# Two-layer conditioned transformer: convolution, attention, feed-forward, differential attention and routed experts

A Trainium2 kernel in Tile, and a series of changes to it. Each change is traced through the code, then its result is given.

The kernel takes four 128-row tiles of `x` and `ctx` through a first layer of convolution, attention and gated feed-forward, then those of `x` through a second layer of differential attention, whose keys and values come from all four, and eight routed experts. `Stream` brings weights into raw slots by DMA from the SP queue, and ScalarE and VectorE split the halves fetched with `get` into a `hi` and a `lo` part, mostly multiplied by `mm3` in three products. With `order` None the stream loads on demand and logs the order of use; with an order it prefetches by it. PSUM is shared by tags of four `mm`, two `tr`, one `av` and one `ad` bank. Generators such as `ada` are advanced in small steps between other work, and the second attention is laid out in `plan` by beat, where `beat` runs the entries flagged `frees` first.

## The inputs

The reference program's inputs, by name, type and shape:

~~~text
x: float32 [1, 256, 1024]
c: float32 [1, 1024]
ctx: float32 [1, 256, 1024]
c_ctx: float32 [1024]
ada_w: float32 [2, 1024, 6144]
ada_b: float32 [2, 6144]
norm1_g: float32 [2, 1024]
norm2_g: float32 [2, 1024]
ev_w_in: float32 [1, 1024, 1792]
ev_conv_w: float32 [1, 31, 512]
ev_ln_g: float32 [1, 512]
ev_ln_b: float32 [1, 512]
ev_q_norm_g: float32 [1, 64]
ev_k_norm_g: float32 [1, 64]
ev_w_out: float32 [1, 1024, 1024]
ev_ffn_wg: float32 [1, 1024, 3584]
ev_ffn_wu: float32 [1, 1024, 3584]
ev_ffn_wd: float32 [1, 3584, 1024]
od_w_in: float32 [1, 1024, 3072]
od_lam: float32 [1, 4, 64]
od_subln_g: float32 [1, 128]
od_w_out: float32 [1, 1024, 1024]
od_router_w: float32 [1, 1024, 8]
od_moe_wg: float32 [1, 8, 1024, 3584]
od_moe_wu: float32 [1, 8, 1024, 3584]
od_moe_wd: float32 [1, 8, 3584, 1024]
final_norm_g: float32 [1024]
~~~

## The kernel

This version passes the check below. Parts that the changes do not touch are left out, as marked.

~~~python
import math
from contextlib import ExitStack
import numpy as np
import concourse.bass as bass
import concourse.tile as tile
from concourse import mybir
from concourse.masks import make_identity
F32 = mybir.dt.float32
F32R = mybir.dt.float32r
I32 = mybir.dt.int32
AF = mybir.ActivationFunctionType
OP = mybir.AluOpType
AX = mybir.AxisListType
D = 1024
F = 3584
NE = 8
LAM_INIT = 0.8 - 0.6 * float(np.exp(-0.3))
class Stream:
    def __init__(self, nc, pool, source, order, raw):
        self.nc, self.pool, self.source = nc, pool, source
        self.rawfree = list(raw)
        self.log = []
        self.order = order
        self.tiles, self.left, self.parts = {}, {}, {}
        self.free = [(f"whi{i}", f"wlo{i}") for i in range(4)]
        self.home = set(self.free)
# ... lines 27 to 29 left out
        self.born = {}
        if order is not None:
            self.dmas = list(dict.fromkeys(r[1] for r in order))
            self.splits = [r[1:] for r in order if r[0] == "s"]
            self.next_dma = self.next_split = 0
    def start(self):
        if self.order is not None:
            self.pump()
    def more(self, tags):
        self.free += tags
        self.home |= set(tags)
    def fewer(self, tags):
        self.home -= set(tags)
        self.free = [t for t in self.free if t in self.home]
    def more_raw(self, slots):
        self.rawfree += slots
        self.start()
    def load(self, key):
        t = self.rawfree.pop(0)
        src = self.source(key)
        self.nc.sync.dma_start(t.rearrange("p (a b) -> p a b", a=src.shape[1]), src)
        self.tiles[key] = t
        self.born[key] = self.ticks
        self.left[key] = 2
    def pump(self):
        while self.next_dma < len(self.dmas):
            if not self.rawfree:
                break
            self.load(self.dmas[self.next_dma])
            self.next_dma += 1
    def used(self, key, n=1):
        self.left[key] -= n
        if self.left[key] == 0:
            self.rawfree.append(self.tiles[key])
        if self.order is not None:
            self.pump()
    def raw(self, key):
        self.log.append(("n", key))
        if self.order is None and key not in self.tiles:
            self.load(key)
        assert key in self.tiles, key
        return self.tiles[key]
    def split(self, key, half):
        assert key in self.tiles, key
        assert self.free, key
        src = self.tiles[key][:, half * 1024:(half + 1) * 1024]
        tags = self.free.pop(0)
        hi = self.pool.tile([128, 1024], F32R, name="whi", tag=tags[0], bufs=1)
        lo = self.pool.tile([128, 1024], F32R, name="wlo", tag=tags[1], bufs=1)
        self.nc.scalar.copy(hi, src)
        self.parts[key, half] = (hi, lo)
        self.slot[key, half] = tags
        self.pending.append((key, src, hi, lo))
    def low(self):
        while self.pending:
            key, src, hi, lo = self.pending.pop(0)
            self.nc.vector.tensor_tensor(lo, src, hi.bitcast(F32), op=OP.subtract)
            self.used(key)
    def step(self, n=1):
        if self.order is None:
            return
        self.low()
        self.ticks += 1
        while n > 0 and self.free and self.next_split < len(self.splits):
            key, half = self.splits[self.next_split]
            if key not in self.tiles or self.ticks - self.born[key] < self.lag:
                return
            self.split(key, half)
            self.next_split += 1
            n -= 1
    def get(self, key, half):
        self.log.append(("s", key, half))
        if self.order is None:
            if key not in self.tiles:
                self.load(key)
            self.split(key, half)
# ... lines 106 to 116 left out
    def done(self, key, *halves):
        for h in halves:
            self.parts.pop((key, h))
            tags = self.slot.pop((key, h))
            if tags in self.home:
                self.free.append(tags)
def build(nc, tc, a, out, order, dbg=None, stop=None):
    ctx = ExitStack()
    pool = ctx.enter_context(tc.tile_pool(name="sb", bufs=1))
    psum = ctx.enter_context(tc.tile_pool(name="ps", bufs=1, space=bass.MemoryType.PSUM))
    ctx.enter_context(tc.manual_schedule())
    def T(shape, name, dt=F32, tag=None, bufs=1):
        return pool.tile(shape, dt, name=name, tag=tag or name, bufs=bufs)
    PB = {"mm": 4, "tr": 2, "av": 1, "ad": 1}
    def PS(tag, shape=None):
        t = psum.tile([128, 512], F32, name=tag, tag=tag, bufs=PB[tag])
        return t
    def W(name="w", n=512):
        t = pool.tile([128, 512], F32, name=name, tag="w", bufs=3)
        return t[:, :n]
    def SM(n, name="sm", dt=F32):
        return pool.tile([128, n], dt, name=name, tag=f"sm{n}_{dt}", bufs=12)
    dump = (lambda n, t: dbg(n, t)) if dbg else (lambda n, t: None)
    mm = nc.tensor.matmul
    def mm3(o, L, R, first, last):
        mm(o, L[0], R[0], start=first, stop=False)
        mm(o, L[0], R[1], start=False, stop=False)
        mm(o, L[1], R[0], start=False, stop=last)
    def parts(hi, lo, src):
        nc.scalar.copy(hi, src)
        nc.vector.tensor_tensor(lo, src, hi.bitcast(F32), op=OP.subtract)
    kview = lambda ap, n: ap.rearrange("(k p) n -> p k n", p=128)
    def source(key):
        kind = key[0]
        if kind == "ada":
            w, c, kk, width = a["ada_w"][key[1]], key[2], 8, 256
            return w[:, c * 256:(c + 1) * 256].rearrange("(k p) n -> p k n", p=128)
        if kind == "win":
            w = a["ev_w_in"][0]
            if key[1] == 3:
                return w[:, 1536:1792].rearrange("(k p) n -> p k n", p=128)
            return w[key[2] * 512:(key[2] + 1) * 512, key[1] * 512:(key[1] + 1) * 512].rearrange(
                "(k p) n -> p k n", p=128)
        if kind == "wout":
            w = a["ev_w_out"][0] if key[1] == 0 else a["od_w_out"][0]
            return w[key[3] * 512:(key[3] + 1) * 512, key[2] * 512:(key[2] + 1) * 512].rearrange(
                "(k p) n -> p k n", p=128)
        if kind in ("fg", "fu"):
            w = a["ev_ffn_wg" if kind == "fg" else "ev_ffn_wu"][0]
            return w[:, key[1] * 256:(key[1] + 1) * 256].rearrange("(k p) n -> p k n", p=128)
        if kind == "fd":
            return a["ev_ffn_wd"][0][key[1] * 256:(key[1] + 1) * 256, :].rearrange("(k p) n -> p k n", p=128)
        if kind == "odin":
            c0 = key[1] * 1024 + key[2] * 256
            return a["od_w_in"][0][:, c0:c0 + 256].rearrange("(k p) n -> p k n", p=128)
        e, c, i = key[1:]
        if kind in ("g", "u"):
            w = a["od_moe_wg" if kind == "g" else "od_moe_wu"][0][e]
            return w[i * 512:(i + 1) * 512, c * 512:(c + 1) * 512].rearrange("(k p) n -> p k n", p=128)
        r = c * 512 + i * 256
        return a["od_moe_wd"][0][e][r:r + 256, :].rearrange("(k p) n -> p k n", p=128)
# ... lines 178 to 182 left out
    X = [T([128, 1024], f"x{t}") for t in range(4)]
    def load_x(t):
        nc.sync.dma_start(X[t], a["x" if t < 2 else "ctx"][0, (t % 2) * 128:(t % 2) * 128 + 128])
# ... lines 186 to 202 left out
    rw = T([128, 8, 8], "rw")
    def bc(t, src, n):
        nc.scalar.dma_start(t, bass.AP(tensor=src.tensor, offset=src.offset, ap=[[0, 128], [1, n]]))
    def late_inputs():
# ... lines 207 to 212 left out
    U = cst[:, 0:128]
# ... lines 214 to 220 left out
    def tr(o, i):
        nc.tensor.transpose(o, i, ident[:i.shape[0], :i.shape[0]])
# ... lines 223 to 238 left out
    mod = {}
    def ada_half(l, m, half, native, tag="ad", evac="ad", ahead=True):
        if half == 0:
            mod[l, m] = T([128, 8, 2], f"mod{l}{m}")
        t = mod[l, m]
        ps = PS(tag)
        for cb in range(2):
            key = ("ada", l, m * 4 + half * 2 + cb)
            o = ps[:, cb * 256:cb * 256 + 256]
            if native:
                r = ws.raw(key).rearrange("p (k n) -> p k n", k=8)
                for k in range(8):
                    mm(o[0:2], s32[:, k, :], r[:, k, :], start=k == 0, stop=k == 7)
                    if k == 3:
                        yield
                ws.used(key, 2)
                yield
            else:
                for h in range(2):
                    un = [x.rearrange("p (k n) -> p k n", k=4) for x in ws.get(key, h)]
                    for k in range(4):
                        for q in range(2):
                            mm(o, s4[:, h * 4 + k, :], un[q][:, k, :], start=h == 0 and k == 0 and q == 0,
                               stop=h == 1 and k == 3 and q == 1)
                    ws.done(key, h)
                    if ahead:
                        ws.step()
                    yield
        nr = 2 if native else 4
        row = W("row")
        nc.scalar.copy(row[0:nr], ps[0:nr])
        yield
        ps = PS(evac)
        for j in range(4):
            tr(ps[:, j * nr:(j + 1) * nr], row[0:nr, j * 128:(j + 1) * 128])
        yield
        j0 = half * 4
        b0 = l * 48 + m * 8 + j0
        bias = prmT[:, b0:b0 + 4].unsqueeze(2).to_broadcast([128, 4, 2])
        if native:
            nc.vector.tensor_tensor(t[:, j0:j0 + 4], ps[:, 0:8].rearrange("p (j s) -> p j s", j=4), bias, op=OP.add)
        else:
            nc.vector.tensor_reduce(t[:, j0:j0 + 4], ps[:, 0:16].rearrange("p (j h s) -> p j s h", j=4, h=2),
                                    op=OP.add, axis=AX.X)
            nc.vector.tensor_tensor(t[:, j0:j0 + 4], t[:, j0:j0 + 4], bias, op=OP.add)
        yield
    def ada(l, m, native):
        for half in range(2):
            yield from ada_half(l, m, half, native)
    def run(g, n=10 ** 9):
        for _ in range(n):
            try:
                next(g)
            except StopIteration:
                return False
        return True
    def norm_cols(l, which):
        g = prmT[:, 96 + 16 * which + 8 * l:96 + 16 * which + 8 * l + 8].unsqueeze(2).to_broadcast([128, 8, 2])
        A = T([128, 8, 2], f"nA{l}{which}")
        nc.vector.scalar_tensor_tensor(A, mod[l, 1 + 3 * which], 1.0, g, op0=OP.add, op1=OP.mult)
        return A, mod[l, 3 * which]
    def gates(l, m, ns, g):
        for s in range(ns):
            for h in range(2):
                p = PS("tr")
                for j in range(4):
                    c = mod[l, m][:, h * 4 + j, s:s + 1]
                    mm(p[:, j * 128:(j + 1) * 128], c.to_broadcast([128, 128]), ident, start=True, stop=True)
                nc.scalar.copy(g[s][:, h * 512:(h + 1) * 512], p)
                yield
    def powm(src, n, scale, eps):
        v = SM(n, "v")
        nc.vector.tensor_scalar(v, src, scale, eps, op0=OP.mult, op1=OP.add)
        r = SM(n, "r")
        nc.gpsimd.tensor_tensor(r, v, mhalf[:, :n], op=OP.pow)
        return r
    def rms_rows(ts, xn):
        ss, rs = {}, {}
        n = len(ts)
        for i in range(n + 2):
            if i < n:
                ss[i] = SM(1, "ss")
                nc.scalar.activation(xn[i], X[ts[i]], AF.Square, accum_out=ss[i])
            if 1 <= i <= n:
                rs[i - 1] = powm(ss.pop(i - 1), 1, 1.0 / D, 1e-6)
            if i >= 2:
                nc.vector.tensor_scalar(xn[i - 2], X[ts[i - 2]], rs.pop(i - 2), None, op0=OP.mult)
            yield
    def xn_tiles(n):
        c = [T([128, 2, 1024], "xnA", tag="cA")] + ([T([128, 2, 1024], "xnB", tag="cB")] if n > 2 else [])
        return [c[i // 2][:, i % 2, :] for i in range(n)]
    def norm_T(xn, AB, hi, lo, dst=None, tags=("mm",)):
        A, B = AB
        n = len(xn)
        prev = None
        for k in range(8):
            p = PS(tags[k % len(tags)])
            for t in range(n):
                tr(p[:, t * 128:(t + 1) * 128], xn[t][:, k * 128:(k + 1) * 128])
            h = W("h", n * 128) if dst is None else dst[:, k]
            nc.scalar.activation(h[:, 0:256], p[:, 0:256], AF.Identity, scale=A[:, k, 0:1], bias=B[:, k, 0:1])
            if n > 2:
                nc.vector.tensor_scalar(h[:, 256:512], p[:, 256:512], A[:, k, 1:2], B[:, k, 1:2], op0=OP.mult,
                                        op1=OP.add)
            if hi is not None:
                if prev is not None:
                    parts(hi[:, k - 1, :], lo[:, k - 1, :], prev)
                prev = h
            yield
        if hi is not None:
            parts(hi[:, 7, :], lo[:, 7, :], prev)
    def norm_into(xn, AB, h, use):
        for k, _ in enumerate(norm_T(xn, AB, *h, tags=("tr", "tr", "av"))):
            ws.step()
            if k >= 2:
                use(k - 2)
        use(6)
        use(7)
    def new_h(name):
        return (T([128, 8, 512], name + "hi", F32R, tag="hThi"), T([128, 8, 512], name + "lo", F32R, tag="hTlo"))
    xn = xn_tiles(4)
    run(rms_rows(range(4), xn))
    hT = new_h("hT")
    scr4 = [T([128, 2, 512], f"scr{i}", tag=f"b{i}") for i in range(4)]
    scr = [scr4[k // 2][:, k % 2] for k in range(8)]
    A = T([128, 8, 2], "nA00")
    def scaled(k):
        p = [PS("mm") for _ in range(2)]
        for t in range(4):
            tr(p[t // 2][:, (t % 2) * 128:(t % 2) * 128 + 128], xn[t][:, k * 128:(k + 1) * 128])
        nc.scalar.activation(scr[k][:, 0:256], p[0][:, 0:256], AF.Copy, scale=A[:, k, 0:1])
        nc.vector.tensor_scalar(scr[k][:, 256:512], p[1][:, 0:256], A[:, k, 1:2], None, op0=OP.mult)
    last = None
    for i in range(4):
        m, half = 1 - i // 2, i % 2
        cur = ada_half(0, m, half, i == 3, ("ad", "av")[i % 2], "tr", i < 2)
        for j in range(4):
            run(cur, 1)
            if last is not None:
                run(last, 1)
            if i == 2 and j == 3:
                nc.vector.scalar_tensor_tensor(A, mod[0, 1], 1.0, prmT[:, 96:104].unsqueeze(2).to_broadcast([128, 8, 2]),
                                               op0=OP.add, op1=OP.mult)
                late_inputs()
            if i == 3:
                scaled(2 * j)
                scaled(2 * j + 1)
        last = cur
    run(last)
    ws.step()
    ws.low()
    B = mod[0, 0]
    for k in range(8):
        for s in range(2):
            c = slice(s * 256, s * 256 + 256)
            nc.scalar.activation(hT[0][:, k, c], scr[k][:, c], AF.Identity, bias=B[:, k, s:s + 1])
            nc.vector.scalar_tensor_tensor(hT[1][:, k, c], scr[k][:, c], B[:, k, s:s + 1],
                                           hT[0][:, k, c].bitcast(F32), op0=OP.add, op1=OP.subtract)
        ws.step()
    dump("hT0", hT[0].bitcast(F32))
    if stop == "norm1":
        ctx.close()
        return ws
    ypad = T([128, 4, 2, 286], "ypad", tag="cA")
    for j in range(4):
        nc.gpsimd.memset(ypad[:, j, :, 0:15], 0.0)
        nc.gpsimd.memset(ypad[:, j, :, 271:286], 0.0)
    cw = T([128, 4, 31], "cw")
    p = PS("tr")
    for j in range(4):
        tr(p[:, j * 128:j * 128 + 31], cwn[:, j * 128:(j + 1) * 128])
    nc.vector.tensor_copy(cw, p.rearrange("p (j w) -> p j w", j=4)[:, :, 0:31])
    a02 = ada(0, 2, False)
    def ag(col, banks):
        for i in range(4):
            un = [t.rearrange("p (k n) -> p k n", k=2) for t in ws.get(("win", col, i // 2), i % 2)]
            for kt in range(2):
                k = i * 2 + kt
                for j in range(4):
                    mm3(banks[j], [t[:, kt, j * 128:(j + 1) * 128] for t in un], [t[:, k, :] for t in hT],
                        k == 0, k == 7)
            ws.done(("win", col, i // 2), i % 2)
# ... lines 421 to 429 left out
    NP = 18
# ... lines 431 to 444 left out
    def conv_p():
        todo = [(j, w) for j in range(4) for w in range(31 - NP, 31)]
        prod = {}
        def product(i):
            j, w = todo[i]
            first = w == 31 - NP
            o = pool.tile([128, 512], F32, name="cp", tag="ptlo" if first else "pthi", bufs=2)
# ... lines 452 to 468 left out
    def conv_rest():
        while run(convg, 1):
            run(convp, 2)
    def conv(p, v):
        run(convp, p)
        run(convg, v)
# ... lines 475 to 490 left out
    CG = T([128, 2, 2, 64], "CG")
    SG = T([128, 2, 2, 64], "SG")
# ... lines 493 to 517 left out
    def kv_proj(t):
        o = bkv[t // 2][:, (t % 2) * 256:(t % 2) * 256 + 256]
        for k in range(8):
            mm3(o, [x[:, k, t * 128:(t + 1) * 128] for x in hT], [x[:, k % 4, :] for x in un[k // 4]], k == 0, k == 7)
    def heads(ap):
        return ap.rearrange("p (h d) -> p h d", d=64)
    def rope_or_gain(t, i, nh, src, r, dst, xq, tmp):
        nc.vector.tensor_tensor(heads(xq), heads(src), r.unsqueeze(2).to_broadcast([128, nh, 64]), op=OP.mult)
        if t < 2:
# ... lines 527 to 531 left out
    def kv_a(t):
        kv = bkv[t // 2][:, (t % 2) * 256:(t % 2) * 256 + 256]
        w = pool.tile([128, 512], F32, name="kw", tag="p", bufs=4)
# ... lines 535 to 555 left out
    def q_proj(t):
        for k in range(8):
            mm3(bq[t], [x[:, k, t * 128:(t + 1) * 128] for x in hT], [x[:, k % 2, :] for x in un[k // 2]],
                k == 0, k == 7)
    def q_a(t):
        sq = W("sq")
        nc.scalar.activation(sq, bq[t], AF.Square)
        ss = SM(8)
        nc.vector.tensor_reduce(ss, heads(sq), op=OP.add, axis=AX.X)
        qst[t] = powm(ss, 8, 1.0 / 64, 1e-6)
    def q_b(t):
        qr = T([128, 512], "qr", tag=f"x{t}")
        xq, tmp = W("qn"), W("qt")
        rope_or_gain(t, 0, 8, bq[t], qst.pop(t), qr, xq, tmp)
        qrs[t] = qr
# ... lines 571 to 575 left out
        def evac():
            for g in range(2):
                parts(qT[0][g][:, :, t * 128:(t + 1) * 128], qT[1][g][:, :, t * 128:(t + 1) * 128],
                      p[:, g * 256:(g + 1) * 256].rearrange("p (j n) -> p j n", j=2))
# ... lines 580 to 640 left out
    fillers = [ada(0, 4, True), ada(0, 3, True)]
    def fill(n):
        while n > 0 and fillers:
            if run(fillers[0], 1):
                n -= 1
            else:
                fillers.pop(0)
    def row_max(sc):
        mx = SM(1, "mx")
        nc.vector.tensor_reduce(mx, sc, op=OP.max, axis=AX.X)
        nm = SM(1, "nm")
        nc.vector.tensor_scalar(nm, mx, -0.125, None, op0=OP.mult)
        return nm
    def row_exp(sc, nm):
        pt = pool.tile([128, 512], F32, name="p", tag="p", bufs=4)[:, :sc.shape[1]]
        sm = SM(1, "sum")
        nc.scalar.activation(pt, sc, AF.Exp, bias=nm, scale=0.125, accum_out=sm)
        return pt, sm
# ... lines 659 to 667 left out
    def ev_max(i):
        st[i] = (st[i], row_max(st[i]))
    def ev_exp(i):
        st[i] = row_exp(*st[i])
    def ev_B(i):
        pt, sm = st[i]
        r = SM(1, "rc")
        nc.vector.reciprocal(r, sm)
        nc.vector.tensor_scalar(pt, pt, r, None, op0=OP.mult)
    def ev_C(i):
        pt, _ = st[i]
        p = PS("tr")[:, :pt.shape[1]]
        for b in range(pt.shape[1] // 128):
            tr(p[:, b * 128:(b + 1) * 128], pt[:, b * 128:(b + 1) * 128])
        st[i] = p
# ... lines 683 to 774 left out
    def residual(t, c0, c1, ps, g, eng=None):
        tmp = pool.tile([128, 512], F32, name="tmp", tag="p", bufs=4)
        nc.vector.tensor_tensor(tmp, ps, g[t // 2][:, c0:c1], op=OP.mult)
        (eng or nc.gpsimd).tensor_tensor(X[t][:, c0:c1], X[t][:, c0:c1], tmp, op=OP.add)
# ... lines 779 to 788 left out
    rr = rms_rows(range(4), xn)
    def w_out(half_, kk, t, bank, un, first, last):
        for kt in range(2):
            k = kk * 2 + kt
            mm3(bank, [x[:, k, t * 128:(t + 1) * 128] for x in cat], [x[:, kt, :] for x in un],
                first and kt == 0, last and kt == 1)
    def w_out_w(half_, kk):
        return [t.rearrange("p (k n) -> p k n", k=2) for t in ws.get(("wout", 0, half_, kk // 2), kk % 2)]
# ... lines 797 to 828 left out
    AB = norm_cols(0, 1)
# ... lines 830 to 833 left out
    def use(k):
        for j in range(2):
            mm3(first[j], [t[:, k % 4, j * 128:(j + 1) * 128] for t in un0[k // 4]], [t[:, k, :] for t in h2],
                k == 0, k == 7)
# ... lines 838 to 842 left out
    def ffn_chunk(c):
        b = {}
        hi = lo = None
        if c < 14:
            hi = pool.tile([128, 2, 512], F32R, name="hidhi", tag=f"b{c % 2}", bufs=1)
            lo = pool.tile([128, 2, 512], F32R, name="hidlo", tag=f"b{2 + c % 2}", bufs=1)
            hid[c] = (hi, lo)
            sg = {}
            for kind in ("fg", "fu"):
# ... lines 852 to 854 left out
                for j in range(2):
# ... lines 856 to 861 left out
                    if kind == "fg":
                        sg[j] = pool.tile([128, 512], F32, name="silu", tag=("pthi", "ptlo")[j], bufs=2)
# ... lines 864 to 872 left out
        if c >= 1:
# ... lines 874 to 876 left out
            for t in range(4):
                for o in range(2):
                    p = PS(("tr", "tr", "av")[i % 3])
                    for f in range(2):
                        mm3(p, [x[:, f, t * 128:(t + 1) * 128] for x in hl],
                            [x[:, o * 512:(o + 1) * 512] for x in un[f]], f == 0, f == 1)
                    residual(t, o * 512, o * 512 + 512, p, g, nc.vector if c == 14 else None)
                    i += 1
                    if i in (2, 4):
                        ws.step()
                    if i == 6 and c % 2:
                        fill(1)
                if c == 14:
                    run(rr, 1)
            ws.done(("fd", c - 1), 0, 1)
            ws.step(2)
    for c in range(15):
        if c == 13:
            ws.fewer(extra)
        if c == 14:
            xn = xn_tiles(4)
            rr = rms_rows(range(4), xn)
        ffn_chunk(c)
    fill(10 ** 6)
    for t in range(4):
        dump(f"x2_{t}", X[t])
    if stop == "ffn0":
        ctx.close()
        return ws
    run(rr)
    AB = norm_cols(1, 0)
    fillers += [ada(1, m, True) for m in (4, 3, 5)]
    fill(2)
    h3 = new_h("h3")
    turned = T([128, 2, 512], "turned", tag="s4")
    nlam = T([128, 1], "nlam")
    gl = T([128, 128], "gl")
    def lam():
        lamb = W("lamb", 256)
        bc(lamb, a["od_lam"], 256)
        bc(gl, a["od_subln_g"], 128)
# ... lines 918 to 922 left out
                                    lamb[:, 128 * i + 64:128 * i + 128], op=OP.mult)
        nc.vector.tensor_reduce(lr, lt.rearrange("p (i n) -> p i n", i=2), op=OP.add, axis=AX.X)
        le = SM(2, "le")
        nc.scalar.activation(le, lr, AF.Exp)
        nc.vector.tensor_tensor(nlam, le[:, 1:2], le[:, 0:1], op=OP.subtract)
        nc.vector.tensor_scalar(nlam, nlam, -LAM_INIT, None, op0=OP.add)
        nc.vector.tensor_scalar(gl, gl, 1.0 - LAM_INIT, None, op0=OP.mult)
        yield
    clock, plan = [0], {}
    def at(t, fn, frees=False):
        plan.setdefault(t, []).append((not frees, fn))
    def beat():
        for _, fn in sorted(plan.pop(clock[0], []), key=lambda e: e[0]):
            fn()
        clock[0] += 1
    q1 = lambda g: [qall[:, g % 2, i] for i in range(2)]
    k1, v1 = {}, {}
    nturn = [0]
    def rotate(g, w, t0, src, t):
        r = turned[:, nturn[0] % 2]
        nturn[0] += 1
        def first():
            if t0 == 0:
                tmp = W("rt")
                for i in range(2):
                    sl = slice(i * 256, i * 256 + 256)
                    rope(r[:, sl], src(i), ropc[:, 0, i], ropc[:, 1, i], 4, tmp[:, sl])
            else:
                nc.scalar.copy(r, src(None))
        hold = []
        def turn():
            p = PS("tr")
            hold.append(p)
            for h in range(2):
                for i in range(2):
                    tr(p[:, h * 256 + i * 128:h * 256 + i * 128 + 128], r[:, i * 256 + h * 128:i * 256 + h * 128 + 128])
        def last():
            pv = hold[0].rearrange("p (h n) -> p h n", h=2)
            if w == 0:
                parts(*[x.rearrange("p (h n) -> p h n", h=2) for x in q1(g)], pv)
            else:
                parts(*[x[:, :, t0 * 128:t0 * 128 + 256] for x in k1[g]], pv)
        d = 1 if t0 else 2
        at(t, first, True)
        at(t + d, turn)
        at(t + d + 1, last, True)
    def k_tiles(g):
        k1[g] = [T([128, 2, 512], f"k1{i}", F32R, tag=f"b{(g % 2) * 2 + i}") for i in range(2)]
    def v_tiles(g):
        v1[g] = [T([128, 4, 256], f"v1{i}", F32R, tag=f"b{4 + (g % 2) * 2 + i}") for i in range(2)]
    def proj_w(g, w):
        return [[t.rearrange("p (k n) -> p k n", k=4) for t in ws.get(("odin", w, g), h)] for h in range(2)]
    def proj_mm(o, un, t, k):
        mm3(o, [x[:, k, t * 128:(t + 1) * 128] for x in h3], [x[:, k % 4, :] for x in un[k // 4]], k == 0, k == 7)
    def proj1(g, skip=False):
        for w, nt in ((0, 2), (1, 4), (2, 4)):
            if skip and w == 0:
                continue
            lead = int(skip and w == 1)
            un = unk if lead else proj_w(g, w)
            for t in range(2 if lead else 0, nt):
                if t % 2 == 0:
                    b = PS("mm")
                for k in range(8):
                    proj_mm(b[:, (t % 2) * 256:(t % 2) * 256 + 256], un, t, k)
                if t == nt - 1:
                    ws.done(("odin", w, g), 0, 1)
                ws.step()
                if t % 2 == 1:
                    if w == 2:
                        if t == 1:
                            v_tiles(g)
                        at(clock[0] + 1, lambda g=g, t0=t - 1, b=b: parts(
                            *[x[:, t0:t0 + 2, :] for x in v1[g]], b.rearrange("p (t n) -> p t n", t=2)), True)
                    else:
                        if w == 1 and t == 1:
                            k_tiles(g)
                        rotate(g, w, t - 1, lambda i, b=b: b if i is None else b[:, i * 256:i * 256 + 256],
                               clock[0] + 1 + lead)
                yield
    st1 = {}
    units1 = [(g, h, t) for g in range(4) for t in range(2) for h in range(2)]
    def od_A(J):
        g, h, t = units1[J]
        st1[J] = []
        for c in range(2):
            rs = slice(c * 64, c * 64 + 64)
            sc = PS("mm")
            mm3(sc, [x[rs, h * 256 + t * 128:h * 256 + t * 128 + 128] for x in q1(g)], [x[rs, h, :] for x in k1[g]],
                True, True)
            st1[J].append(sc)
    def od_exp(J):
        nm = [row_max(sc) for sc in st1[J]]
        st1[J] = [row_exp(sc, m) for sc, m in zip(st1[J], nm)]
    def od_B(J):
# ... lines 1018 to 1021 left out
        nc.vector.tensor_tensor(r[:, 1:2], r[:, 1:2], nlam, op=OP.mult)
        nc.gpsimd.tensor_scalar(p0, p0, r[:, 0:1], 0.0, op0=OP.mult, op1=OP.add)
        st1[J] = (p0, p1, r)
    def od_B2(J):
        p0, p1, r = st1[J]
        nc.vector.scalar_tensor_tensor(p0, p1, r[:, 1:2], p0, op0=OP.mult, op1=OP.add)
        st1[J] = p0
    def od_C(J):
        p = PS("tr")
        for b in range(4):
            tr(p[:, b * 128:(b + 1) * 128], st1[J][:, b * 128:(b + 1) * 128])
        st1[J] = p
    def od_parts(J):
        hl = [pool.tile([128, 512], F32R, name="pt", tag=n, bufs=2) for n in ("pthi", "ptlo")]
        parts(*hl, st1[J])
        st1[J] = hl
    ob = {}
    def od_D(J):
        g, h, t = units1[J]
        hl = st1.pop(J)
        if J % 4 == 0:
            ob[0] = PS("av")
        o = ob[0][:, (J % 4) * 128:(J % 4) * 128 + 128]
        for b in range(4):
            mm3(o, [x[:, b * 128:(b + 1) * 128] for x in hl], [x[:, b, h * 128:(h + 1) * 128] for x in v1[g]],
                b == 0, b == 3)
    def od_norm(g):
        sq = W("osq")
        nc.scalar.activation(sq, ob[0], AF.Square)
        ss = SM(4, "oss")
        nc.vector.tensor_reduce(ss, sq.rearrange("p (j n) -> p j n", j=4), op=OP.add, axis=AX.X)
        ob["r"] = powm(ss, 4, 1.0 / 128, 1e-6)
    def od_gain(g):
        ob["on"] = on = W("on")
        for j in range(4):
            nc.vector.scalar_tensor_tensor(on[:, j * 128:(j + 1) * 128], ob[0][:, j * 128:(j + 1) * 128],
                                           ob["r"][:, j:j + 1], gl, op0=OP.mult, op1=OP.mult)
    def od_turn(g):
        ob["t"] = p = PS("tr")
        for j in range(4):
            _, h, t = units1[j]
            tr(p[:, h * 256 + t * 128:h * 256 + t * 128 + 128], ob["on"][:, j * 128:(j + 1) * 128])
    def od_out(g):
        h0 = g * 2
        parts(och[h0 // 4][:, h0 % 4:h0 % 4 + 2, :], ocl[:, h0:h0 + 2, :], ob["t"].rearrange("p (h n) -> p h n", h=2))
    def plan_att(g, t0, offs):
        for j in range(4):
            J, s = 4 * g + j, t0 + offs[j]
            for d, f in enumerate((od_A, od_exp, od_B, od_B2, od_C, od_parts, od_D)):
                at(s + d, lambda f=f, J=J: f(J), f in (od_exp, od_parts))
        for d, f in enumerate((od_norm, od_gain, od_turn, od_out)):
            at(s + 7 + d, lambda f=f, g=g: f(g), f in (od_gain, od_out))
    unq, unk = proj_w(0, 0), proj_w(0, 1)
    bank = [PS("mm") for _ in range(4)]
    def use(k):
        for i in range(2):
            proj_mm(bank[i][:, 0:256], unq, i, k)
            proj_mm(bank[2 + i][:, 0:256], unk, i, k)
    norm_into(xn, AB, h3, use)
    ws.done(("odin", 0, 0), 0, 1)
    qall = T([128, 2, 2, 512], "qall", F32R, tag="cA")
    ocl = T([128, 8, 256], "ocl", F32R, tag="cB")
    och = [T([128, 4, 256], f"och{i}", F32R, tag=f"x{2 + i}") for i in range(2)]
    k_tiles(0)
    rotate(0, 0, 0, lambda i: bank[i][:, 0:256], 0)
    rotate(0, 1, 0, lambda i: bank[2 + i][:, 0:256], 1)
    lm = lam()
    for g in range(4):
        plan_att(g, 10 * g + 5, (0, 2, 5, 7) if g < 3 else (0, 2, 4, 6))
    for g in range(4):
        pg = proj1(g, g == 0)
        while run(pg, 1):
            beat()
            if 1 <= clock[0] <= 3:
                run(lm, 1)
            if clock[0] % 2:
                fill(1)
    rawx = T([128, 2, 2048], "rawx", tag="hTlo")
    nc.gpsimd.memset(rawx[:, 0, 0:1], 0.0)
    ws.more_raw([rawx[:, i] for i in range(2)])
    gate = [T([128, 1024], "gate2b", tag="b0")]
    gg = gates(1, 2, 1, gate)
    bo = {}
    def w_out1(half_, i, ts, un=None):
        un = un or w_out1_w(half_, i)
        for t in ts:
            for kt in range(2):
                k = i * 2 + kt
                mm3(bo[half_, t], [och[k // 4][:, k % 4, t * 128:(t + 1) * 128], ocl[:, k, t * 128:(t + 1) * 128]],
                    [x[:, kt, :] for x in un], k == 0, k == 7)
    def w_out1_w(half_, i):
        return [t.rearrange("p (k n) -> p k n", k=2) for t in ws.get(("wout", 1, half_, i // 2), i % 2)]
    def w_done(half_, i):
        ws.done(("wout", 1, half_, i // 2), i % 2)
        ws.step()
    for t in range(2):
        bo[0, t] = PS("mm")
    early = iter(range(3))
    while plan:
        beat()
        fill(1)
        if clock[0] in (43, 45):
            run(gg, 1)
        if clock[0] >= 42 and clock[0] % 2 == 0:
            i = next(early, None)
            if i is not None:
                w_out1(0, i, range(2))
                w_done(0, i)
    run(gg)
    for i in early:
        w_out1(0, i, range(2))
        w_done(0, i)
    for i in range(2):
# ... lines 1135 to 1137 left out
    w_done(0, 3)
    xn = xn_tiles(2)
    rr = rms_rows(range(2), xn)
    uns = [w_out1_w(1, i) for i in range(4)]
    for t in range(2):
# ... lines 1143 to 1149 left out
                residual(u, 0, 512, bo[0, u], g)
        residual(t, 512, 1024, bo[1, t], g, nc.vector)
        run(rr, 1)
    for t in range(2):
        dump(f"x3_{t}", X[t])
    if stop == "mix1":
        ctx.close()
        return ws
    run(rr)
    fill(2)
    AB = norm_cols(1, 1)
    lg = PS("av")
    ht = T([128, 8, 256], "ht", tag="cB")
    for _ in norm_T(xn, AB, None, None, ht):
        pass
    nhl = T([128, 2, 2, 1024], "nhl", F32R, tag="hThi")
    for t in range(2):
        parts(nhl[:, 0, t], nhl[:, 1, t], xn[t])
    for t in range(2):
        for k in range(8):
            mm(lg[:, t * 8:t * 8 + 8], ht[:, k, t * 128:(t + 1) * 128], rw[:, k, :], start=k == 0, stop=k == 7)
    fill(4)
    L = T([128, 2, 8], "L")
    nc.vector.tensor_copy(L, lg[:, 0:16].rearrange("p (t e) -> p t e", t=2))
    revb = rev.unsqueeze(1).to_broadcast([128, 2, 8])
    def best(src, n):
        v = T([128, 2], f"v{n}")
        nc.vector.tensor_reduce(v, src, op=OP.max, axis=AX.X)
        e = T([128, 2, 8], f"eq{n}")
        nc.vector.tensor_tensor(e, src, v.unsqueeze(2).to_broadcast([128, 2, 8]), op=OP.is_equal)
        nc.vector.tensor_tensor(e, e, revb, op=OP.mult)
        m = T([128, 2], f"mr{n}")
        nc.vector.tensor_reduce(m, e, op=OP.max, axis=AX.X)
        nc.vector.tensor_tensor(e, revb, m.unsqueeze(2).to_broadcast([128, 2, 8]), op=OP.is_equal)
        return v, e
    v1, o1 = best(L, 1)
    L2 = T([128, 2, 8], "L2")
    nc.vector.scalar_tensor_tensor(L2, o1, -3.0e38, L, op0=OP.mult, op1=OP.add)
    v2, o2 = best(L2, 2)
    e2 = T([128, 2], "e2")
    nc.vector.tensor_tensor(e2, v2, v1, op=OP.subtract)
    nc.scalar.activation(e2, e2, AF.Exp)
    w1 = T([128, 2], "w1")
    nc.vector.tensor_scalar(w1, e2, 1.0, None, op0=OP.add)
    nc.vector.reciprocal(w1, w1)
    nc.vector.tensor_tensor(e2, e2, w1, op=OP.mult)
    comb = T([128, 2, 8], "comb")
    ctmp = T([128, 2, 8], "ctmp")
    nc.vector.tensor_tensor(comb, o1, w1.unsqueeze(2).to_broadcast([128, 2, 8]), op=OP.mult)
    nc.vector.tensor_tensor(ctmp, o2, e2.unsqueeze(2).to_broadcast([128, 2, 8]), op=OP.mult)
    nc.vector.tensor_tensor(comb, comb, ctmp, op=OP.add)
    mask = T([128, 2, 8], "mask")
    ones = pool.tile([128, 512], F32, name="ones", tag="p", bufs=4)[:, 0:128]
    nc.vector.memset(ones, 1.0)
    nc.vector.tensor_tensor(mask, o1, o2, op=OP.add)
    pp = PS("av")
    mm(pp[:, 0:8], U, mask[:, 0], start=True, stop=True)
    mm(pp[:, 8:16], ones, mask[:, 0], start=True, stop=False)
    mm(pp[:, 8:16], U, mask[:, 1], start=False, stop=True)
    mm(pp[:, 16:24], ones, mask[:, 0], start=True, stop=False)
    mm(pp[:, 16:24], ones, mask[:, 1], start=False, stop=True)
    pos = T([128, 2, 8], "pos")
    nc.vector.tensor_copy(pos, pp[:, 0:16].rearrange("p (t e) -> p t e", t=2))
    cmax = T([128, 1], "cmax")
    nc.vector.tensor_reduce(cmax, pp[:, 16:24], op=OP.max, axis=AX.X)
# ... lines 1215 to 1220 left out
    def one_hot(poscol, maskcol, tag):
        S = T([128, 2, 128], "S", F32R, tag=tag)
        for t in range(2):
            nc.vector.tensor_scalar(S[:, t], iota, poscol(t), maskcol(t), op0=OP.is_equal, op1=OP.mult)
        return S
    def back(S, PT):
        p = PS("tr")
        for t in range(2):
            tr(p[:, t * 128:(t + 1) * 128], S[:, t].bitcast(F32))
        nc.vector.tensor_copy(PT, p[:, 0:256])
# ... lines 1231 to 1244 left out
    def gather(e):
        S = one_hot(lambda t: pos[:, t, e:e + 1], lambda t: mask[:, t, e:e + 1], ("CG", "SG")[e % 2])
        yield
        PTs[e] = PTb[:, e % 2]
        back(S, PTs[e])
        hi = T([128, 8, 128], "xghi", F32R, tag=f"b{e % 2}")
        lo = T([128, 8, 128], "xglo", F32R, tag=f"b{2 + e % 2}")
        yield
        for q in range(2):
            hh = W("hg").rearrange("p (k n) -> p k n", k=4)
            rows_of(S, q, hh)
            yield
            parts(hi[:, q * 4:q * 4 + 4], lo[:, q * 4:q * 4 + 4], hh)
        xg[e] = (hi, lo)
        yield
# ... lines 1260 to 1288 left out
    def moe_down(i):
        e, c = steps[i]
        if c == 0:
            acc[e] = (PS("av"), PS("ad"))
        hl = hF.pop(i)
        for f in range(4):
            un = ws.get(("d", e, c, f // 2), f % 2)
            for o in range(2):
                mm3(acc[e][o], [x[:, f * 128:(f + 1) * 128] for x in hl], [x[:, o * 512:(o + 1) * 512] for x in un],
                    c == 0 and f == 0, c == 6 and f == 3)
            ws.done(("d", e, c, f // 2), f % 2)
            ws.step()
            if f == 1:
                side()
        if c == 6:
            hi = T([128, 1024], "ohi", F32R, tag="b4")
            lo = T([128, 1024], "olo", F32R, tag="b5")
            for o in range(2):
                parts(hi[:, o * 512:(o + 1) * 512], lo[:, o * 512:(o + 1) * 512], acc[e][o])
            outp[e] = (hi, lo)
    def combine(hl, PT, col, first):
        for t in range(2):
            for o in range(2):
                p = PS("tr")
                for q in range(2):
                    mm(p, PT[:, t * 128:(t + 1) * 128], hl[q][:, o * 512:(o + 1) * 512], start=q == 0, stop=q == 1)
                y = ya[t][:, o * 512:(o + 1) * 512]
                if first:
                    nc.vector.tensor_scalar(y, p, col(t), None, op0=OP.mult)
                else:
                    nc.vector.scalar_tensor_tensor(y, p, col(t), y, op0=OP.mult, op1=OP.add)
                yield
    ws.step(4)
    fill(10 ** 6)
    run(gather(0))
    jobs = []
    def side():
        while jobs and not run(jobs[0], 1):
            jobs.pop(0)
    n = len(steps)
    for i in range(n + 1):
        if i < n:
            e, c = steps[i]
            if c == 1 and e > 0:
                jobs.append(combine(outp.pop(e - 1), PTs.pop(e - 1), lambda t, e=e: comb[:, t, e - 1:e], e == 1))
            if c == 3 and e + 1 < NE:
                jobs.append(gather(e + 1))
            sg = moe_up(i)
        if i >= 1:
# ... lines 1338 to 1340 left out
    e = NE - 1
    run(combine(outp.pop(e), PTs.pop(e), lambda t: comb[:, t, e:e + 1], False))
    cnt = nc.values_load(cint[0:1, 0:1], min_val=0, max_val=256)
    ecol = T([128, 1], "ecol")
    nc.vector.memset(ecol, 0.0)
    with tc.If(cnt > 128):
        with tc.For_i(0, NE, 1) as ei:
            oh = T([128, 8], "oh")
            nc.vector.tensor_scalar(oh, iota8, ecol, None, op0=OP.is_equal)
            cols = {}
            for nm, src in (("pos", pos), ("mask", mask), ("comb", comb)):
                x = T([128, 2, 8], "x_" + nm, tag="L2")
                nc.vector.tensor_tensor(x, src, oh.unsqueeze(1).to_broadcast([128, 2, 8]), op=OP.mult)
# ... lines 1354 to 1357 left out
            S = one_hot(lambda t: cols["pos"][:, t:t + 1], lambda t: cols["mask"][:, t:t + 1], "CG")
            PT = PTb[:, 0]
# ... lines 1360 to 1364 left out
            def wsrc(name, r0, r1, c0, c1):
                w = a[name][0]
                return w[bass.ds(ei, 1), r0:r1, c0:c1].rearrange("o (k p) n -> p (o k) n", p=128)
# ... lines 1368 to 1421 left out
_INS = ['x', 'c', 'ctx', 'c_ctx', 'ada_w', 'ada_b', 'norm1_g', 'norm2_g', 'ev_w_in', 'ev_conv_w', 'ev_ln_g',
        'ev_ln_b', 'ev_q_norm_g', 'ev_k_norm_g', 'ev_w_out', 'ev_ffn_wg', 'ev_ffn_wu', 'ev_ffn_wd', 'od_w_in',
        'od_lam', 'od_subln_g', 'od_w_out', 'od_router_w', 'od_moe_wg', 'od_moe_wu', 'od_moe_wd', 'final_norm_g']
def constants():
# ... lines 1426 to 1435 left out
    C = np.stack([cos, cos], 2).reshape(256, 64)
    S = np.stack([-sin, sin], 2).reshape(256, 64)
    rope = np.stack([C, S], 0).reshape(2, 2, 128, 64).transpose(2, 0, 1, 3)
    return {"cst": cst, "rope": np.ascontiguousarray(rope, dtype=np.float32)}
def make(arrays, order, dbg=None, stop=None):
    import concourse.bacc as bacc
    nc = bacc.Bacc("TRN2", target_bir_lowering=False, num_devices=1)
    aps = {n: nc.dram_tensor(f"in_{n}_dram", v.shape, mybir.dt.from_np(v.dtype), kind="ExternalInput").ap()
           for n, v in arrays.items()}
    out = nc.dram_tensor("out_0_dram", (1, 256, 1024), F32, kind="ExternalOutput").ap()
# ... lines 1446 to 1457 left out
~~~

## The check

Each version is built for the chip and then run in the instruction-level simulator with its race detector on. The run must end, and the outputs must be finite and agree with the reference within bounds. A version can fail by a data race (a PSUM bank conflict among them), a semaphore race, a deadlock, NaN or inf, wrong values, a read of memory that it has not written, or a refusal by the build. The simulator fills memory that was never written with NaN and refuses most reads of bytes that still belong to an earlier tile. Tile gives a tile its slot at its first write; tiles of one tag take their slots in the order in which the code first writes them, while other ready work may be reordered; a deadlock over slots is found when the kernel is built.

## Change 1, to the kernel above

This one passes the check and is taken as given; some later changes start from it.

~~~diff
--- before.py
+++ after.py
@@ -978,7 +978,7 @@
         for w, nt in ((0, 2), (1, 4), (2, 4)):
             if skip and w == 0:
                 continue
-            lead = int(skip and w == 1)
+            lead = skip and w == 1
             un = unk if lead else proj_w(g, w)
             for t in range(2 if lead else 0, nt):
                 if t % 2 == 0:
~~~

## Change 2, on top of change 1

~~~diff
--- before.py
+++ after.py
@@ -331,14 +331,18 @@
         A, B = AB
         n = len(xn)
         prev = None
+        i = 0
         for k in range(8):
-            p = PS(tags[k % len(tags)])
+            p = []
+            for _ in range(n // 2):
+                p.append(PS(tags[i % len(tags)]))
+                i += 1
             for t in range(n):
-                tr(p[:, t * 128:(t + 1) * 128], xn[t][:, k * 128:(k + 1) * 128])
+                tr(p[t // 2][:, (t % 2) * 128:(t % 2) * 128 + 128], xn[t][:, k * 128:(k + 1) * 128])
             h = W("h", n * 128) if dst is None else dst[:, k]
-            nc.scalar.activation(h[:, 0:256], p[:, 0:256], AF.Identity, scale=A[:, k, 0:1], bias=B[:, k, 0:1])
+            nc.scalar.activation(h[:, 0:256], p[0][:, 0:256], AF.Identity, scale=A[:, k, 0:1], bias=B[:, k, 0:1])
             if n > 2:
-                nc.vector.tensor_scalar(h[:, 256:512], p[:, 256:512], A[:, k, 1:2], B[:, k, 1:2], op0=OP.mult,
+                nc.vector.tensor_scalar(h[:, 256:512], p[1][:, 0:256], A[:, k, 1:2], B[:, k, 1:2], op0=OP.mult,
                                         op1=OP.add)
             if hi is not None:
                 if prev is not None:
@@ -348,7 +352,7 @@
         if hi is not None:
             parts(hi[:, 7, :], lo[:, 7, :], prev)
     def norm_into(xn, AB, h, use):
-        for k, _ in enumerate(norm_T(xn, AB, *h, tags=("tr", "tr", "av"))):
+        for k, _ in enumerate(norm_T(xn, AB, *h, tags=("tr", "tr", "av", "ad"))):
             ws.step()
             if k >= 2:
                 use(k - 2)
@@ -359,15 +363,14 @@
     xn = xn_tiles(4)
     run(rms_rows(range(4), xn))
     hT = new_h("hT")
-    scr4 = [T([128, 2, 512], f"scr{i}", tag=f"b{i}") for i in range(4)]
-    scr = [scr4[k // 2][:, k % 2] for k in range(8)]
+    scr = hT[1].bitcast(F32)
     A = T([128, 8, 2], "nA00")
     def scaled(k):
         p = [PS("mm") for _ in range(2)]
         for t in range(4):
             tr(p[t // 2][:, (t % 2) * 128:(t % 2) * 128 + 128], xn[t][:, k * 128:(k + 1) * 128])
-        nc.scalar.activation(scr[k][:, 0:256], p[0][:, 0:256], AF.Copy, scale=A[:, k, 0:1])
-        nc.vector.tensor_scalar(scr[k][:, 256:512], p[1][:, 0:256], A[:, k, 1:2], None, op0=OP.mult)
+        nc.scalar.activation(scr[:, k, 0:256], p[0][:, 0:256], AF.Copy, scale=A[:, k, 0:1])
+        nc.vector.tensor_scalar(scr[:, k, 256:512], p[1][:, 0:256], A[:, k, 1:2], None, op0=OP.mult)
     last = None
     for i in range(4):
         m, half = 1 - i // 2, i % 2
@@ -391,8 +394,8 @@
     for k in range(8):
         for s in range(2):
             c = slice(s * 256, s * 256 + 256)
-            nc.scalar.activation(hT[0][:, k, c], scr[k][:, c], AF.Identity, bias=B[:, k, s:s + 1])
-            nc.vector.scalar_tensor_tensor(hT[1][:, k, c], scr[k][:, c], B[:, k, s:s + 1],
+            nc.scalar.activation(hT[0][:, k, c], scr[:, k, c], AF.Identity, bias=B[:, k, s:s + 1])
+            nc.vector.scalar_tensor_tensor(hT[1][:, k, c], scr[:, k, c], B[:, k, s:s + 1],
                                            hT[0][:, k, c].bitcast(F32), op0=OP.add, op1=OP.subtract)
         ws.step()
     dump("hT0", hT[0].bitcast(F32))
@@ -929,10 +932,10 @@
         nc.vector.tensor_scalar(gl, gl, 1.0 - LAM_INIT, None, op0=OP.mult)
         yield
     clock, plan = [0], {}
-    def at(t, fn, frees=False):
-        plan.setdefault(t, []).append((not frees, fn))
+    def at(t, *fns):
+        plan.setdefault(t, []).extend(fns)
     def beat():
-        for _, fn in sorted(plan.pop(clock[0], []), key=lambda e: e[0]):
+        for fn in plan.pop(clock[0], []):
             fn()
         clock[0] += 1
     q1 = lambda g: [qall[:, g % 2, i] for i in range(2)]
@@ -963,9 +966,9 @@
             else:
                 parts(*[x[:, :, t0 * 128:t0 * 128 + 256] for x in k1[g]], pv)
         d = 1 if t0 else 2
-        at(t, first, True)
+        at(t, first)
         at(t + d, turn)
-        at(t + d + 1, last, True)
+        at(t + d + 1, last)
     def k_tiles(g):
         k1[g] = [T([128, 2, 512], f"k1{i}", F32R, tag=f"b{(g % 2) * 2 + i}") for i in range(2)]
     def v_tiles(g):
@@ -993,12 +996,11 @@
                         if t == 1:
                             v_tiles(g)
                         at(clock[0] + 1, lambda g=g, t0=t - 1, b=b: parts(
-                            *[x[:, t0:t0 + 2, :] for x in v1[g]], b.rearrange("p (t n) -> p t n", t=2)), True)
+                            *[x[:, t0:t0 + 2, :] for x in v1[g]], b.rearrange("p (t n) -> p t n", t=2)))
                     else:
                         if w == 1 and t == 1:
                             k_tiles(g)
-                        rotate(g, w, t - 1, lambda i, b=b: b if i is None else b[:, i * 256:i * 256 + 256],
-                               clock[0] + 1 + lead)
+                        rotate(g, w, t - 1, lambda i, b=b: b if i is None else b[:, i * 256:i * 256 + 256], clock[0] + 1)
                 yield
     st1 = {}
     units1 = [(g, h, t) for g in range(4) for t in range(2) for h in range(2)]
@@ -1068,9 +1070,9 @@
         for j in range(4):
             J, s = 4 * g + j, t0 + offs[j]
             for d, f in enumerate((od_A, od_exp, od_B, od_B2, od_C, od_parts, od_D)):
-                at(s + d, lambda f=f, J=J: f(J), f in (od_exp, od_parts))
+                at(s + d, lambda f=f, J=J: f(J))
         for d, f in enumerate((od_norm, od_gain, od_turn, od_out)):
-            at(s + 7 + d, lambda f=f, g=g: f(g), f in (od_gain, od_out))
+            at(s + 7 + d, lambda f=f, g=g: f(g))
     unq, unk = proj_w(0, 0), proj_w(0, 1)
     bank = [PS("mm") for _ in range(4)]
     def use(k):
@@ -1120,9 +1122,8 @@
     while plan:
         beat()
         fill(1)
-        if clock[0] in (43, 45):
+        if clock[0] >= 42 and clock[0] % 2 == 0:
             run(gg, 1)
-        if clock[0] >= 42 and clock[0] % 2 == 0:
             i = next(early, None)
             if i is not None:
                 w_out1(0, i, range(2))
~~~

The change gives each token pair its own bank in `norm_T`, adds `ad` to its tags, lays `scr` over `hT[1]`, and runs each beat in insertion order with earlier rotations. Two things are to be checked: whether `ad` has no unfinished `ada_half` accumulation when `norm_into` first writes it, and whether insertion order frees each bank and `turned` half before its next write.

`fill(10 ** 6)` empties `fillers` before `fillers += [ada(1, m, True) for m in (4, 3, 5)]`, and `fill(2)` then takes two yields of `ada(1, 4)`. They put the eight `cb` 0 matmuls into the only `ad` bank. The `cb` 1 matmuls and `nc.scalar.copy(row[0:nr], ps[0:nr])` come with `fill(1)` calls after `norm_into`. There n is 4, so k = 0 takes `tr`, `tr` and k = 1 takes `av`, `ad`. The k = 1 transpose of `xn[2]` waits for the bank, the bank for the copy, the copy for `cb` 1, and `cb` 1 is written behind the transpose on TensorE, whose order `tc.manual_schedule()` keeps as written.

Insertion order does keep `turned`: at beat 2 the query `turn` of half 0 was planned before the key `first` that rewrites it. The banks hold a second fault. `gg` steps at clock 42, after beat 41 gave both `tr` banks to `od_turn(2)` and `od_C(13)`, and its copy precedes on ScalarE the `parts` copies that release them. `norm_into` comes earlier in the code, so the build stops at `ad`.

Verdict: it deadlocks.

Result: the version deadlocked.

~~~text
DeadlockException: Deadlock detected!
Tile ad_6619 (needed by I-6622, InstMatmult from kernel.py::222) is waiting for a slot of tag 'ad' (without tag= or offset=, a tile's tag is its name) of pool 'ps' (bufs=1); all of that tag's slots are held by ad_6572.
If the tiles on a line above must be live at the same time, raise bufs= for their tag or give some of them another tag.
  line 1454, in kernel: _, order = make(arrays, None)
  line 1447, in make: with tile.TileContext(nc) as tc:
~~~

## Change 3, to the kernel above

~~~diff
--- before.py
+++ after.py
@@ -331,14 +331,18 @@
         A, B = AB
         n = len(xn)
         prev = None
+        i = 0
         for k in range(8):
-            p = PS(tags[k % len(tags)])
+            p = []
+            for _ in range(n // 2):
+                p.append(PS(tags[i % len(tags)]))
+                i += 1
             for t in range(n):
-                tr(p[:, t * 128:(t + 1) * 128], xn[t][:, k * 128:(k + 1) * 128])
+                tr(p[t // 2][:, (t % 2) * 128:(t % 2) * 128 + 128], xn[t][:, k * 128:(k + 1) * 128])
             h = W("h", n * 128) if dst is None else dst[:, k]
-            nc.scalar.activation(h[:, 0:256], p[:, 0:256], AF.Identity, scale=A[:, k, 0:1], bias=B[:, k, 0:1])
+            nc.scalar.activation(h[:, 0:256], p[0][:, 0:256], AF.Identity, scale=A[:, k, 0:1], bias=B[:, k, 0:1])
             if n > 2:
-                nc.vector.tensor_scalar(h[:, 256:512], p[:, 256:512], A[:, k, 1:2], B[:, k, 1:2], op0=OP.mult,
+                nc.vector.tensor_scalar(h[:, 256:512], p[1][:, 0:256], A[:, k, 1:2], B[:, k, 1:2], op0=OP.mult,
                                         op1=OP.add)
             if hi is not None:
                 if prev is not None:
@@ -348,7 +352,7 @@
         if hi is not None:
             parts(hi[:, 7, :], lo[:, 7, :], prev)
     def norm_into(xn, AB, h, use):
-        for k, _ in enumerate(norm_T(xn, AB, *h, tags=("tr", "tr", "av"))):
+        for k, _ in enumerate(norm_T(xn, AB, *h, tags=("tr", "tr", "av", "ad"))):
             ws.step()
             if k >= 2:
                 use(k - 2)
~~~

The change makes `norm_T` transpose each pair of token tiles into its own PSUM bank and adds `ad` to the tags that `norm_into` rotates through. Two things are to be checked: whether the single `ad` bank holds no unfinished `ada_half` of the fillers when `norm_T` first writes it, and whether `p[0]` and `p[1]` hold the columns that the evacuations read for both values of `n`.

`fill(10 ** 6)` empties `fillers`, so after `fillers += [ada(1, m, True) for m in (4, 3, 5)]` the call `fill(2)` takes the first two yields of `ada(1, 4)`. They cover `cb` 0, eight matmuls into `ps = PS(tag)`. `PB` gives `ad` one bank, held until `cb` 1 is added and `nc.scalar.copy(row[0:nr], ps[0:nr])` has read it, in steps that later `fill(1)` calls take.

`norm_into(xn, AB, h3, use)` comes between. With n = 4, k = 0 takes `tr`, `tr` and k = 1 takes `av`, `ad`. The k = 1 transpose of `xn[2]` waits for the `ad` slot, the slot for the copy, the copy for `cb` 1. `cb` 1 is written after that transpose on TensorE, whose order `tc.manual_schedule()` keeps as written. The circle is closed.

For n = 4, `t // 2` and `t % 2` put tiles 0 and 1 in columns 0 to 255 of `p[0]`, tiles 2 and 3 in those of `p[1]`. For n = 2 there is one bank, and `if n > 2` guards `p[1]`. The columns are right.

Verdict: it deadlocks.

Result: the version deadlocked.

~~~text
DeadlockException: Deadlock detected!
Tile ad_6623 (needed by I-6626, InstMatmult from kernel.py::222) is waiting for a slot of tag 'ad' (without tag= or offset=, a tile's tag is its name) of pool 'ps' (bufs=1); all of that tag's slots are held by ad_6576.
If the tiles on a line above must be live at the same time, raise bufs= for their tag or give some of them another tag.
  line 1457, in kernel: _, order = make(arrays, None)
  line 1450, in make: with tile.TileContext(nc) as tc:
~~~

## Change 4, on top of change 1

~~~diff
--- before.py
+++ after.py
@@ -359,15 +359,14 @@
     xn = xn_tiles(4)
     run(rms_rows(range(4), xn))
     hT = new_h("hT")
-    scr4 = [T([128, 2, 512], f"scr{i}", tag=f"b{i}") for i in range(4)]
-    scr = [scr4[k // 2][:, k % 2] for k in range(8)]
+    scr = hT[1].bitcast(F32)
     A = T([128, 8, 2], "nA00")
     def scaled(k):
         p = [PS("mm") for _ in range(2)]
         for t in range(4):
             tr(p[t // 2][:, (t % 2) * 128:(t % 2) * 128 + 128], xn[t][:, k * 128:(k + 1) * 128])
-        nc.scalar.activation(scr[k][:, 0:256], p[0][:, 0:256], AF.Copy, scale=A[:, k, 0:1])
-        nc.vector.tensor_scalar(scr[k][:, 256:512], p[1][:, 0:256], A[:, k, 1:2], None, op0=OP.mult)
+        nc.scalar.activation(scr[:, k, 0:256], p[0][:, 0:256], AF.Copy, scale=A[:, k, 0:1])
+        nc.vector.tensor_scalar(scr[:, k, 256:512], p[1][:, 0:256], A[:, k, 1:2], None, op0=OP.mult)
     last = None
     for i in range(4):
         m, half = 1 - i // 2, i % 2
@@ -391,8 +390,8 @@
     for k in range(8):
         for s in range(2):
             c = slice(s * 256, s * 256 + 256)
-            nc.scalar.activation(hT[0][:, k, c], scr[k][:, c], AF.Identity, bias=B[:, k, s:s + 1])
-            nc.vector.scalar_tensor_tensor(hT[1][:, k, c], scr[k][:, c], B[:, k, s:s + 1],
+            nc.scalar.activation(hT[0][:, k, c], scr[:, k, c], AF.Identity, bias=B[:, k, s:s + 1])
+            nc.vector.scalar_tensor_tensor(hT[1][:, k, c], scr[:, k, c], B[:, k, s:s + 1],
                                            hT[0][:, k, c].bitcast(F32), op0=OP.add, op1=OP.subtract)
         ws.step()
     dump("hT0", hT[0].bitcast(F32))
@@ -997,8 +996,7 @@
                     else:
                         if w == 1 and t == 1:
                             k_tiles(g)
-                        rotate(g, w, t - 1, lambda i, b=b: b if i is None else b[:, i * 256:i * 256 + 256],
-                               clock[0] + 1 + lead)
+                        rotate(g, w, t - 1, lambda i, b=b: b if i is None else b[:, i * 256:i * 256 + 256], clock[0] + 1)
                 yield
     st1 = {}
     units1 = [(g, h, t) for g in range(4) for t in range(2) for h in range(2)]
@@ -1120,9 +1118,8 @@
     while plan:
         beat()
         fill(1)
-        if clock[0] in (43, 45):
+        if clock[0] >= 42 and clock[0] % 2 == 0:
             run(gg, 1)
-        if clock[0] >= 42 and clock[0] % 2 == 0:
             i = next(early, None)
             if i is not None:
                 w_out1(0, i, range(2))
~~~

The change lays `scr` over `hT[1]`, drops `lead` from the beat given to `rotate`, and steps `gg` on even beats from 42. Two things are to be checked: whether each half of `turned` is read by its `turn` before a later rotation's `first` writes it in the order `beat` sorts, and whether `hT[0]` is made from each `scr` slice before `hT[1]` overwrites that slice.

Rotations alternate halves of `turned`; the third, group 0's keys of tiles 2 and 3, reuses half 0 from the first, the queries. The queries' `turn` is planned for beat 2. Without `lead` the third `first` lands on 1 + 1 = 2 with `frees`, and `beat` sorts it ahead of that `turn`, so keys are transposed as queries. Each `hT[1]` write reads `hT[0]` of its slice, so it follows the activation that read `scr`; that order holds.

The build stops elsewhere. `gg` takes its first step at clock 42, right after beat 41, in which `od_turn(2)` (32 + 9) and `od_C(13)` (37 + 4) took both `tr` banks. Their readers, `od_out(2)` and `od_parts(13)`, are in beat 42. The `mm` in `gates` waits for a third bank, and its `nc.scalar.copy` waits for `mm`. The `parts` copies that would release a bank stand behind that copy on ScalarE, whose order `tc.manual_schedule()` keeps as written. The mixed half would show only in values, after the build.

Verdict: it deadlocks.

Result: the version deadlocked.

~~~text
DeadlockException: Deadlock detected!
Tile tr_8823 (needed by I-8824, InstMatmult from kernel.py::306) is waiting for a slot of tag 'tr' (without tag= or offset=, a tile's tag is its name) of pool 'ps' (bufs=2); all of that tag's slots are held by tr_8785, tr_8803.
If the tiles on a line above must be live at the same time, raise bufs= for their tag or give some of them another tag.
  line 1450, in kernel: _, order = make(arrays, None)
  line 1443, in make: with tile.TileContext(nc) as tc:
~~~

## Change 5, on top of change 1

~~~diff
--- before.py
+++ after.py
@@ -963,9 +963,9 @@
             else:
                 parts(*[x[:, :, t0 * 128:t0 * 128 + 256] for x in k1[g]], pv)
         d = 1 if t0 else 2
-        at(t, first, True)
+        at(t, first)
         at(t + d, turn)
-        at(t + d + 1, last, True)
+        at(t + d + 1, last)
     def k_tiles(g):
         k1[g] = [T([128, 2, 512], f"k1{i}", F32R, tag=f"b{(g % 2) * 2 + i}") for i in range(2)]
     def v_tiles(g):
~~~

The change plans the `first` and `last` steps of `rotate` without the `frees` flag, so `beat` no longer moves them ahead of unflagged work. Two things are to be checked: whether `last` has written all of `k1` and `q1` before the `od_A` that reads them, and whether the `mm` and `tr` banks that `first` and `last` release are free when other steps of that beat write new ones.

`plan_att` is called before the projection loop and plans `od_A` of unit 0 for beat 5. In that loop `proj1` reaches t = 3 of group 0 at clock 1 and calls `rotate` with 1 + 1 + 1 = 3: `first` at 3, `turn` at 4, `last` at 5. The sort in `beat` is stable, so with neither entry flagged the earlier planned `od_A` goes first. The queries' `last` ran at beat 3 and that of key columns 0 to 255 at beat 4. Columns 256 to 511 of `k1[0]` are written only behind `od_A`, which reads all 512 in `x[rs, h, :]`. In tag `b0` they still hold `hidhi` of FFN chunk 12, so the read is refused, and a chip would score against those values.

At beat 5 `od_A` takes two `mm` banks and the value projection's `b` one, three of four. At beat 21 `od_turn(0)` and `od_C(5)` precede a `last` holding a `tr` bank, three tiles for two banks, but that `last` is on ScalarE and VectorE and needs neither, so the bank comes free.

Verdict: it reads memory that it has not written, or goes out of bounds.

Result: the version read memory that it had not written, or went out of bounds.

~~~text
RuntimeError: Attempt to read data for sbuf tensor k10_6790 (id: 973) accessed memory that's potentially conflicting with
  - hidhi_5911 (line 847, 
~~~
